# A change to a kernel

A Trainium2 kernel in Tile. Each change is traced through the code before it is run; then its result is given, and at the end why.

## The inputs

From the reference program:

~~~python
D_MODEL = 1024
BATCH = 1
SEQ = 512
DEPTH = 2
GRID_W = 64
CTX_LEN = 256
N_EVEN = (DEPTH + 1) // 2
N_ODD = DEPTH // 2
EPS = 1e-6
ML_HEADS = 4
ML_DK = 64
ML_DV = 128
ML_CHUNK = 64
SC_WIDTH = D_MODEL // 2
CONV_K = 3
HYB_SIZES = (ML_HEADS * ML_DK, ML_HEADS * ML_DK, ML_HEADS * ML_DV, ML_HEADS * ML_DV, 4 * ML_HEADS, SC_WIDTH, SC_WIDTH, SC_WIDTH)
HYB_IN = sum(HYB_SIZES)
HYB_OUT = ML_HEADS * ML_DV + SC_WIDTH
ATT_HEADS = 16
KV_HEADS = 4
HEAD_DIM = 64
ATT_IN = (ATT_HEADS + 2 * KV_HEADS) * HEAD_DIM
Q_BLOCK = 128
ROPE_THETA = 10000.0
MLP_HIDDEN = 4 * D_MODEL
MEM_LEN = 256
ROPE_THETA_2 = 500000.0
MLA_HEADS = 8
MLA_NOPE = 64
MLA_ROPE = 32
MLA_V = 64
MLA_Q_LORA = 384
MLA_KV_LORA = 256
DIFF_HEADS = 8
DIFF_D = 64
DIFF_ROT = DIFF_D // 4
MEM_HEADS = 4
MEM_HD = 128
N_BRANCH = 3
D_FF = 4 * D_MODEL
DEEPNORM_ALPHA = (2 * DEPTH) ** 0.25
DEEPNORM_BETA = (8 * DEPTH) ** -0.25
LN_EPS = 1e-5
MLA_OUT = MLA_HEADS * MLA_V
DIFF_QK = DIFF_HEADS * 2 * DIFF_D
def setup_inputs(seed=0):
    out = dict(first_inputs(seed))
    for name, value in second_inputs(seed + 1).items():
        if name != "x":
            out[name + "_2"] = value
    return out
def setup_inputs(seed=0):
    import zlib
    import numpy as np
    out = dict(_drawn_inputs(seed))
    spreads = {}
    factors = {'mlstm_norm_g': 5.931,
     'q_norm_g': 8.0,
     'k_norm_g': 8.0,
     'b_gate_2': 8.0,
     'mla_q_norm_2': 8.0,
     'mla_kv_norm_2': 8.0,
     'mla_w_uq_2': 3.527,
     'diff_lambda_2': 5.394,
     'diff_subln_2': 8.0}
    for name, (base, spread) in spreads.items():
        noise = np.random.default_rng([zlib.crc32(name.encode()), seed]).standard_normal(out[name].shape)
        drawn = base * np.exp(spread * noise) if base else spread * noise
        out[name] = __import__('jax').numpy.asarray(drawn.astype(out[name].dtype))
    for name, factor in factors.items():
        out[name] = (out[name] * factor).astype(out[name].dtype)
    return out
~~~

## The kernel

This version passes the check below. Parts that the changes do not touch are left out, as marked.

~~~python
import math
from contextlib import ExitStack
import numpy as np
import concourse.bass as bass
import concourse.tile as tile
from concourse import mybir
F32 = mybir.dt.float32
F32R = mybir.dt.float32r
I32 = mybir.dt.int32
AF = mybir.ActivationFunctionType
ALU = mybir.AluOpType
AX = mybir.AxisListType
PSUM = bass.MemoryType.PSUM
DRAM = bass.MemoryType.DRAM
P = 128
# ... lines 16 to 173 left out
def _axial():
# ... lines 175 to 181 left out
    return np.stack([c, s], 1).astype(np.float32)
def host_arrays(i):
# ... lines 184 to 188 left out
    return {
# ... lines 190 to 196 left out
        "cc": np.ascontiguousarray(np.stack([i["c"][0], i["c_ctx"]])),
# ... lines 198 to 259 left out
class Kern:
# ... lines 261 to 274 left out
    def pool(self, es, name, bufs=1, space=None, side=None):
# ... lines 276 to 281 left out
    def t(self, pool, shape, dt=F32, tag=None, bufs=None):
        self.n += 1
        kw = {}
        if bufs is not None:
            kw["bufs"] = bufs
        return pool.tile(shape, dt, tag=tag or f"t{self.n}", name=f"{tag or 't'}_{self.n}", **kw)
# ... lines 288 to 348 left out
        to = self.pos + 1
# ... lines 350 to 466 left out
    def rms_stats(self, s, pp, wk):
# ... lines 468 to 476 left out
        st = self.t(pp, [P, 512], tag="st", bufs=2)
        self.colsum(st, acc, s.n)
        return self.rsqrt(self.meanvar(st[:, :s.n // P], s.n // P, 1024, 1e-6), s.n // P)
    def rms_apply(self, s, r, A, B, pp, wk):
        bc = self.t(pp, [P, 512], tag="st", bufs=2)
        self.bcast(bc, r, s.n // P)
        for b in range(KB):
            x = self.tmp(wk, s.n)
            self.nc.vector.scalar_tensor_tensor(out=x, in0=s.X[:, b, s.sl], scalar=A[:, b:b + 1], in1=bc[:, :s.n], op0=ALU.mult, op1=ALU.mult)
# ... lines 486 to 494 left out
    def ln_part(self, s, g, b_, pp, wk, out=None):
# ... lines 496 to 501 left out
        st = self.t(pp, [P, 512], tag="st", bufs=2)
        self.colsum(st, acc, n)
        mu = self.meanvar(st[:, :n // P], n // P, 1024, 0.0)
        bc = self.t(pp, [P, 512], tag="st", bufs=2)
        self.bcast(bc, mu, n // P)
        acc2 = self.tmp(wk, n, "acc", 2)
        for b in range(KB):
            x = X[:, b, s.sl]
            nc.vector.tensor_tensor(out=x, in0=x, in1=bc[:, :n], op=ALU.subtract)
# ... lines 511 to 514 left out
        st = self.t(pp, [P, 512], tag="st", bufs=2)
        self.colsum(st, acc2, n)
        r = self.rsqrt(self.meanvar(st[:, :n // P], n // P, 1024, 1e-5), n // P)
        bc = self.t(pp, [P, 512], tag="st", bufs=2)
        self.bcast(bc, r, n // P)
        for b in range(KB):
            x = X[:, b, s.sl]
            y = self.tmp(wk, n)
            nc.vector.scalar_tensor_tensor(out=y, in0=x, scalar=g[:, b:b + 1], in1=bc[:, :n], op0=ALU.mult, op1=ALU.mult)
# ... lines 524 to 530 left out
        self.run(self.gemm(outs, w, c0, P, [src(s) for s in streams], ks))
# ... lines 532 to 542 left out
    def mlp(self, n1, n2, L, full, parts, pp, wk, nk, evac, after, mid=None):
# ... lines 544 to 585 left out
    def build(self):
        nc, ctx = self.nc, self.ctx
        self.cp = self.pool(ctx, "const")
        self.sm = self.pool(ctx, "small")
# ... lines 590 to 620 left out
    def layer0(self, es, er):
# ... lines 622 to 625 left out
        with ExitStack() as e1:
# ... lines 627 to 647 left out
            nc.scalar.activation(out=th, in_=cc, func=AF.Tanh, scale=0.5)
# ... lines 649 to 690 left out
        pp = self.pool(es, "ps1", bufs=2, space=PSUM)
# ... lines 692 to 713 left out
    def mixer(self, es, Hx, Hc):
        nc = self.nc
        pm = self.pool(es, "mix")
        pp = self.pool(es, "psm", bufs=2, space=PSUM)
# ... lines 718 to 724 left out
        gp = self.t(rp, [P, 6, 4, 36], tag="gp")
# ... lines 726 to 728 left out
        nc.gpsimd.memset(gp, 0.0)
# ... lines 730 to 734 left out
        def block(w):
            o = [self.t(pp, [P, 512], tag="pc", bufs=1)[:, :TC], self.t(pp, [P, 512], tag="px")]
# ... lines 737 to 741 left out
        for nm, dst, sc in (("hq", q, 0.125), ("hk", k, 1.0)):
            for j in range(2):
                self.run(block(self.weight(f"{nm}{j}")))
                for d, s in parts(dst[:, j, :], self._o):
                    nc.scalar.activation(out=d, in_=s, func=AF.Copy, scale=sc)
# ... lines 747 to 750 left out
        for half in range(2):
            ws = [self.weight(f"hv{half}_0"), self.weight(f"hv{half}_1")]
            for i, (act, sl) in enumerate(tok):
                o = self.t(pp, [P, 512], tag="px")
                self.run(self.gemm_tok(o[:, :264], ws, act, sl, [0, 4]))
                nc.scalar.copy(out=va[:, i, 2 * half:2 * half + 2, 0:128], in_=o[:, 0:256].rearrange("p (h d) -> p h d", h=2))
                nc.vector.tensor_copy(out=gp[:, i, 2 * half, 0:4], in_=o[:, 256:260])
                nc.vector.tensor_copy(out=gp[:, i, 2 * half + 1, 32:36], in_=o[:, 260:264])
# ... lines 759 to 763 left out
        def G():
            for j in range(4):
                for c in block(self.weight(f"ho{j}")):
                    yield c
                for d, s in parts(og[:, j, :], self._o):
                    nc.scalar.activation(out=d, in_=s, func=AF.Tanh, scale=0.5)
# ... lines 770 to 799 left out
        with ExitStack() as e2:
            self.weave(self.mlstm(e2, e_rows, rp, pm, pp, q, kz, va, ktm, gp, og), G(), 1.0)
# ... lines 802 to 806 left out
    def mlstm(self, es, e_rows, rp, pm, pp, q, kz, va, ktm, gp, og):
# ... lines 808 to 812 left out
        def rows(dst, kind, bias):
            for lo, hi, tag in ((0, 2, "ms"), (2, 6, "ms")):
                ps = self.t(pp, [P, 512], tag=tag)
                for i, j in enumerate(range(lo, hi)):
                    o = ps[:R, i * P:(i + 1) * P]
                    self.mm(o, gp[:, j, kind, :], ident, start=True, stop=False)
                    self.mm(o, gp[:, NAT_B[j], kind + 1, :], rev, start=False, stop=True)
# ... lines 820 to 823 left out
        nc.scalar.activation(out=C_, in_=C_, func=AF.Exp, scale=-1.0)
# ... lines 825 to 847 left out
        nc.scalar.activation(out=E_, in_=E_, func=AF.Exp, scale=-1.0)
# ... lines 849 to 874 left out
        st = self.t(pm, [P, 2, 5, 2, 129], tag="st")
        for j in range(5):
            for d in range(2):
# ... lines 878 to 885 left out
                if j == 0:
                    nc.scalar.copy(out=st[:, d, 0].rearrange("p a b -> p (a b)"), in_=ps[:, :258])
                else:
                    for pr in range(2):
                        nc.vector.scalar_tensor_tensor(out=st[:, d, j, pr, :], in0=st[:, d, j - 1, pr, :], scalar=gbc[:, 2 * d + pr, j:j + 1], in1=ps[:, pr * 129:(pr + 1) * 129], op0=ALU.mult, op1=ALU.add)
# ... lines 891 to 907 left out
        for c in range(6):
# ... lines 909 to 914 left out
            for d in range(2):
# ... lines 916 to 939 left out
                for h in range(4):
# ... lines 941 to 943 left out
                    if j > 0:
                        self.mm(o, qe[64 * i:64 * i + 64, pr, :], st[64 * i:64 * i + 64, d, j - 1, pr, :], start=False, stop=True)
# ... lines 946 to 964 left out
    def softmax(self, S, out, scale, ssum):
# ... lines 966 to 969 left out
        if scale != 1.0:
            nc.vector.tensor_scalar(out=nm[:, 1:2], in0=b, scalar1=scale, scalar2=None, op0=ALU.mult)
            b = nm[:, 1:2]
        nc.scalar.activation(out=out, in_=S, func=AF.Exp, bias=b, scale=scale, accum_out=ssum)
# ... lines 974 to 992 left out
    def layer1_kv(self, ea):
# ... lines 994 to 1004 left out
        if True:
            with ExitStack() as e1:
# ... lines 1007 to 1015 left out
                def kproj(j, act, d):
                    o = self.t(pp, [P, 512], tag="px")[:, :d.stop - d.start]
# ... lines 1018 to 1020 left out
                def vproj(i):
                    act, sl = tok[i]
                    o = self.t(pp, [P, 512], tag="px")
# ... lines 1024 to 1026 left out
                tok = [(Hc, slice(0, P)), (Hc, slice(P, 2 * P))] + [(Hx, slice(i * P, (i + 1) * P)) for i in range(4)]
                for j in range(2):
                    kproj(j, Hc, slice(0, TC))
                vproj(0)
                vproj(1)
                for j in range(2):
                    kproj(j, Hx, slice(TC, TA))
                def kprep(j):
                    kf, sq = kfs[j]
                    st = self.t(pp, [P, 512], tag="st", bufs=2)
                    self.colsum(st, sq, TA, self.cs("ind2"))
                    r = self.rsqrt(self.meanvar(st[:, :12], 12, 64, 1e-6), 12)
                    bc = [self.t(pp, [P, 512], tag="st", bufs=2), self.t(pp, [P, 512], tag="bc", bufs=1)]
                    rx = self.t(xp, [P, 12, 64], tag="rx", bufs=1)
                    nc.scalar.copy(out=rx, in_=r.rearrange("p (h o) -> p h o", o=1).to_broadcast([P, 12, 64]))
                    yield
                    for i in range(6):
                        b = bc[i >= 2]
                        i0 = i if i < 2 else i - 2
                        self.mm(b[:, i0 * P:(i0 + 1) * P], rx[:, 2 * i:2 * i + 2, :].rearrange("p h o -> p (h o)"), self.cs("ident"))
                    kg = self.vec("kg")
                    nc.vector.scalar_tensor_tensor(out=kf[:, :TC], in0=kf[:, :TC], scalar=kg, in1=bc[0][:, :TC], op0=ALU.mult, op1=ALU.mult)
                    nc.vector.scalar_tensor_tensor(out=kf[:, TC:], in0=kf[:, TC:], scalar=kg, in1=bc[1], op0=ALU.mult, op1=ALU.mult)
                    self.rope(xp, kf[:, TC:], P, tab[:, 0, :], tab[:, 1, :], mask, kf[:, TC:])
                    for i in range(2):
                        s, hd = slice(64 * i, 64 * i + 64), 2 * j + i
                        o_ = slice(64 - 64 * i, 128 - 64 * i)
                        nc.scalar.copy(out=K2[s, hd, :], in_=kf[s, :])
                        nc.scalar.copy(out=K2[o_, hd, :], in_=kf[s, :])
                        for d, e in ((s, nc.vector), (o_, nc.gpsimd)):
                            e.tensor_tensor(out=K3[d, hd, :], in0=kf[s, :], in1=K2[s, hd, :].bitcast(F32), op=ALU.subtract)
                    yield
                gens = [kprep(0), kprep(1)]
                for i in range(2, 6):
                    vproj(i)
                    next(gens[(i - 2) // 2])
    def layer1_att(self, ea):
        nc = self.nc
        Hx, K2, K3, V, tab, g8 = self.H, self.K2, self.K3, self.V, self.tab, self.g8
        mask = [i ^ 16 for i in range(32)]
        if True:
            op = self.pool(ea, "o1")
            O = (self.t(op, [P, KB, T], F32R, tag="Oh"), self.t(op, [P, KB, T], F32R, tag="Ol"))
            with ExitStack() as e2:
                ap = self.pool(e2, "att1")
                pp = self.pool(e2, "psa", bufs=2, space=PSUM)
                self.mark("l1 att")
                self.att1(ap, pp, O)
        self.O1 = O
        xp = self.er1 = ExitStack()
        xp = self.pool(self.er1, "xmid", side="right")
        X = self.X = self.t(xp, [P, KB, T], tag="X")
        nc.sync.dma_start(out=X, in_=self.xd)
        with ExitStack() as e2:
            nk = self.pool(e2, "nrm1")
            pp = self.pool(e2, "ps2", bufs=6, space=PSUM)
            self.more(e2, 3, "aout")
            AB = self.rms_cols(self.cp, 1, 1)
            full = [Stream(X, Hx, 0, T, "x")]
            parts = [Stream(X, Hx, 0, 256, "x"), Stream(X, Hx, 256, 512, "x")]
            self.mark("aout")
            self.proj8("aout", [(k, k) for k in range(KB)], lambda s: tuple(o_[:, :, s.sl] for o_ in O), full, parts, pp, lambda s, n, o: self.res1(s, n, o, 16),
                       lambda s: self.rms_apply(s, self.rms_stats(s, pp, nk), *AB[0], pp, nk))
    def att1(self, ap, pp, O):
        nc = self.nc
        Hx, K2, K3, V, tab, g8 = self.H, self.K2, self.K3, self.V, self.tab, self.g8
        mask = [i ^ 16 for i in range(32)]
        ident = self.cs("ident")
        N = 64
        W, px, qf, sq, rx, t1, t2, Q = {}, {}, {}, {}, {}, {}, {}, {}
        small = []
        def proj(g, k):
            if k == 0:
                px[g] = self.t(pp, [P, 512], tag="px", bufs=1)
            w = W[g]
            ah, al = Hx
            for x, (a, c) in enumerate(((w[0], ah), (w[0], al), (w[1], ah))):
                self.mm(px[g], a[:, k, :P], c[:, k, :], start=k == 0 and x == 0, stop=k == KB - 1 and x == 2)
        def evac(g):
            qf[g] = self.t(ap, [P, T], tag="qf", bufs=2)
            sq[g] = self.t(ap, [P, T], tag="rp1", bufs=1)
# ... lines 1108 to 1114 stand in the diff
            small.append(lambda: nc.vector.tensor_scalar(out=v, in0=st[:, :8], scalar1=1.0 / 64, scalar2=1e-6, op0=ALU.mult, op1=ALU.add))
            small.extend(ops)
            rx[g] = r
        def spread(g):
            r = rx[g]
# ... lines 1120 to 1126 stand in the diff
            nc.vector.scalar_tensor_tensor(out=qf[g], in0=qf[g], scalar=g8, in1=bc, op0=ALU.mult, op1=ALU.mult)
        def rope1(g):
            t1[g] = self.t(ap, [P, T], tag="rp1", bufs=1)
            t2[g] = self.t(ap, [P, T], tag="rp2", bufs=1)
            nc.vector.stream_shuffle(out=t2[g], in_=qf[g], mask=mask)
            nc.gpsimd.tensor_tensor(out=t2[g], in0=t2[g], in1=tab[:, 1, :], op=ALU.mult)
        def rope2(g):
            nc.vector.tensor_tensor(out=t1[g], in0=qf[g], in1=tab[:, 0, :], op=ALU.mult)
        def rope3(g):
            nc.gpsimd.tensor_tensor(out=qf[g], in0=t1.pop(g), in1=t2.pop(g), op=ALU.add)
        def stack(g, i):
            if i == 0:
                Q[g] = self.t(ap, [P, 2, T], F32R, tag="q2", bufs=2)
            q = Q[g]
            s, o_ = slice(64 * i, 64 * i + 64), slice(64 - 64 * i, 128 - 64 * i)
            nc.scalar.copy(out=q[s, i, :], in_=qf[g][s, :])
            nc.vector.tensor_tensor(out=q[o_, i, :], in0=qf[g][s, :], in1=q[s, i, :].bitcast(F32), op=ALU.subtract)
        def tick(n=1):
            for f in small[:n]:
                f()
            del small[:n]
        S, Pm, nm, ss, pt, os_, ot = {}, {}, {}, {}, {}, {}, {}
        def scores(i):
            b, u = i // 8, i % 4
            S[i] = self.t(pp, [P, 2, 512], tag="s")
            for kk in range(2):
                ks = slice(kk * 384, kk * 384 + 384)
                q = Q[b][:, i // 4 % 2, u * P:(u + 1) * P]
                self.mm(S[i][:, kk, :384], q, K2[:, b // 2, ks], start=True, stop=False)
                self.mm(S[i][:, kk, :384], q, K3[:, b // 2, ks], start=False, stop=True)
        def rowmax(i):
            nm[i] = self.t(self.sm, [P, 2], tag="nm", bufs=4)[:, 0:1]
            nc.vector.tensor_reduce(out=nm[i], in_=S[i][:, :, :384], axis=AX.XY, op=ALU.max, negate=True)
        def exp(i):
            Pm[i] = self.t(ap, [P, TA], tag="P", bufs=3)
            ss[i] = self.t(self.sm, [P, 1], tag="ssum", bufs=4)
            nc.scalar.activation(out=Pm[i].rearrange("p (a b) -> p a b", a=2), in_=S.pop(i)[:, :, :384], func=AF.Exp, bias=nm.pop(i), scale=1.0, accum_out=ss[i])
        def norm(i):
            r = ss.pop(i)
            nc.vector.reciprocal(out=r, in_=r)
            nc.gpsimd.tensor_tensor(out=Pm[i], in0=Pm[i], in1=r.to_broadcast([P, TA]), op=ALU.mult)
        def tr(i, hf):
            if i % 2 == 0:
                pt[i // 2, hf] = [self.t(ap, [P, 3, 256], F32R, tag=f"pt{x}", bufs=4) for x in "hl"]
            us = slice((i % 2) * P, (i % 2) * P + P)
            p = Pm[i] if hf == 0 else Pm.pop(i)
            self.transposed(pp, p[:, hf * 384:hf * 384 + 384], 3, *(x[:, :, us] for x in pt[i // 2, hf]))
        def av(p, hf):
            b, h4 = p // 4, p // 2
            if p % 2 == 0 and hf == 0:
                os_[h4] = self.t(pp, [P, 512], tag="o", bufs=1)
            o = os_[h4][:, (p % 2) * 256:(p % 2) * 256 + 256]
            x2 = pt.pop((p, hf))
            for kb in range(3):
                for x in range(2):
                    self.mm(o, V[:, 3 * hf + kb, b // 2, :], x2[x][:, kb, :], start=hf == 0 and kb == 0 and x == 0, stop=hf == 1 and kb == 2 and x == 1)
        def fin(h4):
            b, hh = h4 // 2, h4 % 2
            o = os_.pop(h4)
            tp = self.t(ap, [64, T], tag="otmp", bufs=1)
            nc.scalar.copy(out=tp, in_=o[64:128, :])
            if hh == 0:
                ot[0] = self.t(ap, [P, T], tag="ot", bufs=1)
            nc.vector.tensor_tensor(out=ot[0][64 * hh:64 * hh + 64, :], in0=o[0:64, :], in1=tp, op=ALU.add)
        for g in range(2):
            W[g] = self.weight(f"aq{g}")
            for k in range(KB):
                proj(g, k)
            if g == 0:
                evac(0)
                stat(0)
                tick(len(small))
                spread(0)
                scale(0)
                rope1(0)
                rope2(0)
                rope3(0)
                for i in range(2):
                    stack(0, i)
        W[2] = self.weight("aq2")
        with self.tc.manual_schedule():
            for i in range(N + 6):
                b, u = i // 8, i % 8
                g = b + 1
                gq, gp = g < 8, g + 1 < 8
                if i < N:
                    scores(i)
                if 0 <= i - 1 < N:
                    norm(i - 1)
                if i % 4 == 0 and 0 <= i // 4 - 2 < 16:
                    fin(i // 4 - 2)
                if i < N:
                    rowmax(i)
                if u == 0 and gq:
                    evac(g)
                tick()
# ... lines 1223 to 1254 stand in the diff
    def layer1_mlp(self, es):
        nc = self.nc
        X, H = self.X, self.H
        with self.er1:
            pp = self.pool(es, "ps3", bufs=6, space=PSUM)
            wk = self.pool(es, "mlp1")
            self.more(es, 3, "f1_1", "f2_1")
            full = [Stream(X, H, 0, T, "x")]
            parts = [Stream(X, H, 0, 256, "x"), Stream(X, H, 256, 512, "x")]
            def after(s):
                for b in range(KB):
                    self.split(H[0][:, b, s.sl], H[1][:, b, s.sl], X[:, b, s.sl])
            self.mlp("f1", "f2", 1, full, parts, pp, wk, wk, lambda s, n, o, e: self.res1(s, n, o, 40), after, mid=self.second_tables)
            if self.stop == "l1":
                nc.sync.dma_start(out=self.a["out"], in_=X)
    def stack_q(self, q, src):
        nc = self.nc
        for i in range(2):
            s, o_ = slice(64 * i, 64 * i + 64), slice(64 - 64 * i, 128 - 64 * i)
            nc.scalar.copy(out=q[s, i, :], in_=src[s, :])
            nc.vector.tensor_tensor(out=q[o_, i, :], in0=src[s, :], in1=q[s, i, :].bitcast(F32), op=ALU.subtract)
    def second_tables(self):
        nc = self.nc
        with ExitStack() as es:
            wk = self.pool(es, "tab")
            pi = self.t(wk, [P, T], I32, tag="pi")
            pf = self.t(wk, [P, T], tag="pf")
            a = self.t(wk, [P, T], tag="a")
            kk = self.t(wk, [P, T], tag="kk")
            u = self.t(wk, [P, T], tag="u")
            o = self.t(wk, [P, 4, T], tag="o")
            nc.sync.dma_start(out=pi, in_=self.a["pos"].to_broadcast([P, T]))
            nc.vector.tensor_copy(out=pf, in_=pi)
            magic = 12582912.0
            c1 = 6.28125
            c2 = float(np.float32(1.9340515136718750e-03))
            c3 = 2 * math.pi - c1 - c2
            ts = nc.vector.tensor_scalar
            for i in range(2):
                ts(out=a, in0=pf, scalar1=self.cs("inv", 2 * i, 2 * i + 1), scalar2=None, op0=ALU.mult)
                ts(out=kk, in0=a, scalar1=1.0 / (2 * math.pi), scalar2=None, op0=ALU.mult)
                ts(out=kk, in0=kk, scalar1=magic, scalar2=None, op0=ALU.add)
                ts(out=kk, in0=kk, scalar1=-magic, scalar2=None, op0=ALU.add)
                for c in (c1, c2, c3):
                    nc.vector.scalar_tensor_tensor(out=a, in0=kk, scalar=-c, in1=a, op0=ALU.mult, op1=ALU.add)
                for ph in range(2):
                    if ph == 1:
                        ts(out=a, in0=a, scalar1=math.pi / 2, scalar2=None, op0=ALU.add)
                    for sgn, op in ((1.0, ALU.is_gt), (-1.0, ALU.is_lt)):
                        ts(out=u, in0=a, scalar1=sgn * math.pi, scalar2=-sgn * 2 * math.pi, op0=op, op1=ALU.mult)
                        nc.vector.tensor_tensor(out=a, in0=a, in1=u, op=ALU.add)
                    ts(out=u, in0=a, scalar1=3.1415925, scalar2=-3.1415925, op0=ALU.min, op1=ALU.max)
                    nc.scalar.activation(out=o[:, 2 * i + 1 - ph, :], in_=u, func=AF.Sin)
                ts(out=o[:, 2 * i + 1, :], in0=o[:, 2 * i + 1, :], scalar1=self.cs("inv", 2 * i + 1, 2 * i + 2), scalar2=None, op0=ALU.mult)
            ts(out=o[:, 2, :], in0=o[:, 2, :], scalar1=self.cs("inv", 4, 5), scalar2=self.cs("inv", 5, 6), op0=ALU.mult, op1=ALU.add)
            nc.sync.dma_start(out=self.tabs, in_=o)
    def second(self, L):
        nc = self.nc
        H = self.H
        ks = [(k, k) for k in range(KB)]
        with ExitStack() as es:
            with ExitStack() as ep:
                pp = self.pool(ep, "pss", bufs=2, space=PSUM)
                newO = lambda p: [self.t(p, [P, 4, T], F32R, tag=f"O{x}") for x in "hl"]
                er = ep.enter_context(ExitStack())
                with ExitStack() as e1:
                    mp = self.pool(e1, "mla")
                    self.mark(f"s{L} mla proj")
                    st = self.mla_proj(L, mp, pp)
                    mgp = self.pool(es, "mgp", side="right")
                    mg = self.t(mgp, [P, KB, T], tag="mg")
                    lay = self.pool(er, "lay", side="right")
                    O_mla = newO(lay)
                    G = self.gate_pre(L, 0, mg, pp)
                    with ExitStack() as e2:
                        ap = self.pool(e2, "mlaa")
                        self.mark(f"s{L} mla att")
                        self.weave(self.mla_att(L, st, ap, pp, O_mla), G, 0.5)
                lay2 = self.pool(er, "lay2", side="right")
                O_mem = newO(lay2)
# ... lines 1335 to 1374 left out
    def mla_proj(self, L, mp, pp):
# ... lines 1376 to 1382 left out
        with ExitStack() as es:
# ... lines 1384 to 1395 left out
            def proj(j, w=None, sl=slice(0, T)):
                w = w or self.weight(f"c{L}_{j}")
                o = self.t(pp, [P, 512], tag="px")[:, :sl.stop - sl.start]
                self.run(self.gemm([o], w, 0, P, [tuple(h[:, :, sl] for h in H)], [(k, k) for k in range(KB)]))
                nc.scalar.copy(out=cf[:, j, sl], in_=o)
                which = j >= 3
                if j in (0, 3):
                    if sl.start == 0:
                        accs[which] = self.t(cp, [P, T], tag="acc", bufs=2)
                    nc.scalar.activation(out=accs[which][:, sl], in_=o, func=AF.Square)
                else:
                    s = self.t(cp, [P, T], tag="rp2", bufs=1)[:, sl]
                    nc.scalar.activation(out=s, in_=o, func=AF.Square)
                    nc.vector.tensor_tensor(out=accs[which][:, sl], in0=accs[which][:, sl], in1=s, op=ALU.add)
            def stat(which):
                st = self.t(pp, [P, 512], tag="t")
                self.colsum(st, accs[which], T)
                return self.rsqrt(self.meanvar(st[:, :4], 4, 256 if which else 384, 1e-6), 4)
            def apply(which, r):
                bc = self.t(pp, [P, 512], tag="t")
                self.bcast(bc, r, 4)
                for j in ((3, 4) if which else (0, 1, 2)):
                    g = self.vec(f"kvn{L}", j - 3) if which else self.vec(f"qn{L}", j)
                    nc.vector.scalar_tensor_tensor(out=cf[:, j, :], in0=cf[:, j, :], scalar=g, in1=bc, op0=ALU.mult, op1=ALU.mult)
                    self.split(cH[0][:, j, :], cH[1][:, j, :], cf[:, j, :])
            ws = [self.weight(f"c{L}_{j}") for j in range(3)]
            for sl in (slice(0, 256), slice(256, T)):
                for j in range(3):
                    proj(j, ws[j], sl)
            proj(3)
            rq = stat(False)
            proj(4)
            apply(False, rq)
            w = self.weight(f"kpe{L}")
            o = self.t(pp, [P, 512], tag="px")
# ... lines 1431 to 1440 left out
            for j in range(2):
                o = self.t(pp, [P, 512], tag="px")
                self.run(self.gemm([o], w, j * P, P, [cH], q3))
                self.rope(cp, o, P, tab[:, 0, :], tab[:, 1, :], mask, qp[:, j, :])
            rk = stat(True)
            for i in range(2):
                w = self.weight(f"uq{L}_{i}")
                for j in range(2):
                    o = self.t(pp, [P, 512], tag="px")
# ... lines 1450 to 1454 left out
            for j in range(4):
                o = self.t(pp, [P, 512], tag="px")
# ... lines 1457 to 1459 left out
            for i in range(4):
                o = self.t(pp, [P, 512], tag="px")
# ... lines 1462 to 1464 left out
    def mla_att(self, L, st, ap, pp, O):
        nc = self.nc
        qn, qp, kn, K, V = st
        Q = [[self.t(ap, [P, T], F32R, tag=f"Q{e}{x}") for x in "hl"] for e in range(2)]
        scale = 96 ** -0.5
# ... lines 1470 to 1507 left out
        for i in range(n + 4):
            if i < n:
# ... lines 1510 to 1518 left out
                self.softmax(S, Pm, scale, ss)
# ... lines 1520 to 1532 left out
    def gate_pre(self, L, b, mg, pp):
        nc = self.nc
        for n in range(8):
            w = self.weight(f"g{L}_{8 * b + n}")
            o = self.t(pp, [P, 512], tag="px")
            yield from self.gemm([o], w, 0, P, [self.H], [(k, k) for k in range(KB)])
            self.tanh_gate(L, b, n, o, mg[:, n, :])
    def tanh_gate(self, L, b, n, o, dst):
        hb = self.t(self.sm, [P, 1], tag="hb", bufs=2)
        self.nc.vector.tensor_scalar(out=hb, in0=self.vec(f"bg{L}", 8 * b + n), scalar1=0.5, scalar2=None, op0=ALU.mult)
        self.nc.scalar.activation(out=dst, in_=o, func=AF.Tanh, bias=hb, scale=0.5)
    def wb0(self, L, O, mg, pp):
        nc = self.nc
        yield ("need", f"mq{L}")
        for q in range(4):
            w = self.weight(f"wb0_{L}_{q}")
            for i in range(2):
                n = 2 * q + i
                o = self.t(pp, [P, 512], tag="px")
                yield from self.gemm([o], w, i * P, P, [O], [(k, k) for k in range(4)])
                nc.vector.scalar_tensor_tensor(out=mg[:, n, :], in0=mg[:, n, :], scalar=1.0, in1=o, op0=ALU.add, op1=ALU.mult)
    def branch(self, L, b, Os, mg, pp, wk, M=None):
        nc = self.nc
        for q in range(4):
            ts = []
            for i in range(2):
                n = 2 * q + i
                w = self.weight(f"g{L}_{8 * b + n}")
                o = self.t(pp, [P, 512], tag="px")
# ... lines 1562 to 1566 left out
            for i in range(2):
# ... lines 1568 to 1570 left out
                o = self.t(pp, [P, 512], tag="px")
# ... lines 1572 to 1576 left out
                if M:
                    nc.scalar.activation(out=M[0][:, n, :], in_=mg[:, n, :], func=AF.Copy, scale=0.5)
                    nc.vector.scalar_tensor_tensor(out=M[1][:, n, :], in0=mg[:, n, :], scalar=0.5, in1=M[0][:, n, :].bitcast(F32), op0=ALU.mult, op1=ALU.subtract)
    def mem_att(self, L, mp, pp, O):
# ... lines 1581 to 1590 left out
        for h in range(4):
            w = self.weight(f"mq{L}_{h}")
            o = self.t(pp, [P, 512], tag="px")
# ... lines 1594 to 1596 left out
        scale = 128 ** -0.5
# ... lines 1598 to 1620 left out
        for i in range(8 + 3):
            if i < 8:
# ... lines 1623 to 1633 left out
                nc.vector.tensor_scalar(out=nm, in0=nm, scalar1=scale, scalar2=None, op0=ALU.mult)
                Pm = self.t(mp, [P, 2, 256], tag="P", bufs=3)
                for u in range(2):
                    nc.scalar.activation(out=Pm[:, u, :], in_=S[:, u, :], func=AF.Exp, bias=nm[:, u:u + 1], scale=scale, accum_out=ss[:, u:u + 1])
# ... lines 1638 to 1645 left out
    def diff_side(self, L, dp, pp, O_mem, mg):
# ... lines 1647 to 1653 left out
        def qk(h):
# ... lines 1655 to 1659 left out
            for nm in ("dq", "dk"):
                w = self.weight(f"{nm}{L}_{h}")
                o = self.t(pp, [P, 512], tag="px")
# ... lines 1663 to 1676 left out
        def pair(p):
# ... lines 1678 to 1682 left out
            for i in range(4):
                o = self.t(pp, [P, 512], tag="px")
# ... lines 1685 to 1694 left out
    def diff_att(self, L, ap, pp, newO):
# ... lines 1696 to 1707 left out
        scale = 0.125
# ... lines 1709 to 1736 left out
        def stat(h):
            st = self.t(pp, [P, 512], tag="t")
            self.colsum(st, on[h][1], T)
            on[h].append(self.rsqrt(self.meanvar(st[:, :4], 4, 128, 1e-5), 4))
        def fin(h):
            ot, sq, r = on.pop(h)
            bc = self.t(pp, [P, 512], tag="t")
            self.bcast(bc, r, 4)
            nc.vector.scalar_tensor_tensor(out=ot, in0=ot, scalar=sg, in1=bc, op0=ALU.mult, op1=ALU.mult)
# ... lines 1746 to 1748 left out
        for i in range(n + 6):
            if i < n:
# ... lines 1751 to 1762 left out
                for m in range(2):
# ... lines 1764 to 1767 left out
                    self.softmax(S, Pm, scale, ss[:, m:m + 1])
# ... lines 1769 to 1778 left out
                if u == 3:
                    add(i + 4, lambda h=h: stat(h))
# ... lines 1781 to 1808 left out
~~~

## The check

Each version is built for the chip and then run in the instruction-level simulator with its race detector on. The run must end, and the outputs must be finite and agree with the reference within bounds. A version can fail by a data race, a semaphore race, a deadlock, NaN or inf, wrong values, a read of memory that it has not written, or a refusal by the build. The simulator fills memory that was never written with NaN and refuses most reads of bytes that still belong to an earlier tile. Tile gives a tile its slot at its first write; tiles of one tag take their slots in the order in which the code first writes them, while other ready work may be reordered; a deadlock over slots is found when the kernel is built. The race detector takes semaphore waits and drains, with what follows from them, as order. Queue order serves between TensorE's matmuls and transposes, except in the row-tile case below; on another engine it does not order a compute instruction's write after an earlier compute instruction's read, whatever the distance. It also counts as data races, when nothing orders them, two engines on one PSUM bank and 32-partition quadrant, reads included; two matmuls from different row tiles of one tiling mode into one bank and quadrant; and two Pool instructions in which different Q7 cores both read or both write the same 16 partitions, the cores being counted from each operand's start partition. A wait on an engine's compute instruction covers its earlier compute instructions. Most reads of SBUF or PSUM bytes last written under another tensor's name are refused, padding included.

## Change 1, to the kernel above

~~~diff
--- before.py
+++ after.py
@@ -1108,7 +1108,7 @@
             nc.scalar.copy(out=qf[g], in_=px[g])
             nc.scalar.activation(out=sq[g], in_=px.pop(g), func=AF.Square)
         def stat(g):
-            st = self.t(pp, [P, 512], tag="t")
+            st = self.t(pp, [P, 512], tag="px", bufs=1)
             self.colsum(st, sq.pop(g), T, self.cs("ind2"))
             v = self.t(self.sm, [P, 32], F32, tag="var", bufs=2)[:, :8]
             r, ops = self.rsqrt_ops(v, 8)
@@ -1120,7 +1120,7 @@
             rx[g] = self.t(ap, [P, T], tag="rp2", bufs=1)
             nc.scalar.copy(out=rx[g].rearrange("p (h o) -> p h o", o=64), in_=r.rearrange("p (h o) -> p h o", o=1).to_broadcast([P, 8, 64]))
         def scale(g):
-            bc = self.t(pp, [P, 512], tag="t")
+            bc = self.t(pp, [P, 512], tag="px", bufs=1)
             r = rx.pop(g)
             for i in range(4):
                 self.mm(bc[:, i * P:(i + 1) * P], r[:, i * P:(i + 1) * P], ident)
@@ -1223,32 +1223,34 @@
                 for hf in range(2):
                     if 0 <= i - 2 < N:
                         tr(i - 2, hf)
-                    tick()
+                    tick(2)
                 if i < N:
                     exp(i)
-                if u == 4 and b:
+                if u == 7 and b:
                     self.split(O[0][:, b - 1, :], O[1][:, b - 1, :], ot[0], eng=nc.gpsimd)
-                if gp:
-                    proj(g + 1, u)
+                if gq and u == 6:
+                    stack(g, 0)
+                    stack(g, 1)
                 if gq and u == 0:
                     stat(g)
-                if gq and u == 4:
-                    tick(len(small))
-                    spread(g)
+                if gq and u == 3:
+                    scale(g)
+                if gp and u >= 4:
+                    proj(g + 1, 2 * u - 8)
+                    proj(g + 1, 2 * u - 7)
                 if 0 <= i - 4 < N:
                     av((i - 4) // 2, i % 2)
                 if gq and u == 4:
-                    scale(g)
-                if gq and u == 5:
                     rope1(g)
                     rope2(g)
-                if gq and u == 6:
+                if gq and u == 5:
                     rope3(g)
-                    stack(g, 0)
-                    stack(g, 1)
-                if u == 2 and g + 2 < 8:
+                if u == 1 and g + 2 < 8:
                     W[g + 2] = self.weight(f"aq{g + 2}")
                 tick()
+                if gq and u == 2:
+                    tick(len(small))
+                    spread(g)
     def res1(self, s, n, o, c):
         x = s.X[:, n, s.sl]
         self.nc.vector.scalar_tensor_tensor(out=x, in0=o, scalar=self.mods[:, 1, 0, c + n:c + n + 1], in1=x, op0=ALU.mult, op1=ALU.add)
~~~

### Trace

1. The diff, in order.
- `stat`: `st` moves from PSUM tag "t" to tag "px" with bufs=1.
- `scale`: `bc` moves the same way.
- Inside the `hf` loop, `tick()` becomes `tick(2)`, which affects only how many of the queued small operations are issued at each call.
- `self.split(O[0][:, b - 1, :], ... ot[0])` moves from `u == 4 and b` to `u == 7 and b`.
- `proj(g + 1, u)` at each u becomes two calls, `2 * u - 8` and `2 * u - 7`, for u >= 4.
- `stack(g, 0)`, `stack(g, 1)` stay at u == 6 but move earlier in the iteration.
- `spread` moves from u == 4 to the end of u == 2, `scale` from 4 to 3, `rope1`/`rope2` from 5 to 4, `rope3` from 6 to 5.
- The fetch of `W[g + 2]` moves from u == 2 to u == 1.

2. PSUM space. In pool "psa", "s" is [P, 2, 512] fp32, two banks in two slots, so 4 banks; "o" has 1 and "px" has 1. If `transposed` still uses "t", as its `pp` argument suggests (its body is left out), that tag has 2. The total is at most the previous 8, since no tag gains a slot.

3. Can the single "px" slot deadlock? Before the loop the first writes go px[0], st(0), bc(0), px[1]. px[0] is last read by the two ScalarE lines of `evac(0)`, which precede `stat(0)`. st(0) is read by the first queued lambda, and `tick(len(small))` issues it before `scale(0)`. bc(0) is read by the `scalar_tensor_tensor` inside `scale(0)`, before `proj(1, 0)` opens px[1]. Every last reader precedes the next first write.

4. The same slot inside the loop, b = 0, g = 1. At i = 0, `evac(1)` reads px[1], then `stat(1)` writes st, and the closing `tick()` issues the lambda that reads st. At i = 3, `scale(1)` writes and reads bc. At i = 4, `proj(2, 0)` and `proj(2, 1)` open px[2]; i = 5, 6, 7 add k = 2,3, 4,5 and 6,7. At i = 8, `evac(2)` reads it. For the k range: 2*4-8 = 0 to 2*7-7 = 7, so all eight blocks, with start at k = 0 and stop at k = 7 = KB - 1 (D_MODEL is 1024, P is 128). At b = 6, g = 7: `gp` is false, and st(7), bc(7) are the last px tiles. The slot chain is acyclic.

5. The SBUF tags. "rp1" with one slot: sq[g] is written at u = 0 and read by `colsum` at u = 0; t1[g] is first written in `rope2` at u = 4 and read in `rope3` at u = 5; the next sq comes at the following u = 0. "rp2": rx[g] is written at the end of u = 2 and read by the matmuls of `scale` at u = 3; t2[g] is written at u = 4 and read at u = 5. Each handover follows the last read of its predecessor.

6. Does `spread` see a finished r? `tick(len(small))` at the end of u = 2 empties the list before `spread(g)` runs, however many operations `tick(2)` had already issued. Only `stat` appends to `small`. It closes there.

7. Q. `stack(g, ·)` at u = 6 reads qf[g] after `rope3(g)` at u = 5 of the earlier iteration. Scores of block b = g begin at the next u = 0 and read `Q[b]`, already written. "q2" has two slots; Q[g - 2] was last read at the end of block g - 2. The operands and engines are those of the same lines as before, so legality is unchanged.

8. Weights. `W[g + 2]` is fetched at u = 1 while `W[g + 1]` still has readers at u = 4 to 7. Formerly it was fetched at u = 2 with readers of `W[g + 1]` remaining at u = 3 to 7. In both layouts W[g + 1] and W[g + 2] coexist and W[g] is finished. The body of `weight` is left out; the order of its calls is unchanged.

9. Does the moved `split` meet the right `ot[0]`? `fin(i // 4 - 2)` runs at i % 4 == 0. For b = 1: i = 8 gives fin(0), which opens ot[0] and writes rows 0 to 63; i = 12 gives fin(1), rows 64 to 127. At i = 15, u = 7, the split fills `O[..][:, 0, :]`. fin(2) at i = 16 opens the next "ot" tile after that reader. A middle trip, b = 4: fin(6) at 32, fin(7) at 36, split of index 3 at 39. These are in order.

10. The last trip of the same line. The loop is `for i in range(N + 6)` with N = 64, so i runs 0 to 69. For b = 8, i is 64 to 69 and u is 0 to 5. fin(14) runs at i = 64 and fin(15) at i = 68, where 68 // 4 - 2 = 15 < 16. The old condition `u == 4 and b` was met at i = 68 and wrote `O[..][:, 7, :]`. The new condition `u == 7 and b` would need i = 71, which the range does not reach. The splits therefore run at i = 15, 23, 31, 39, 47, 55, 63: seven times, for indices 0 to 6.

11. Is index 7 written elsewhere? The diff shows the loop's tail through to `def res1`: the last lines are `tick()` and the u == 2 block, and nothing follows the loop. In `layer1_att`, `O` is created as two fresh tiles "Oh" and "Ol" of [P, KB, T] in pool "o1", with no memset, and `att1` is the only writer printed. So the eighth 512-column block of both tiles stays unwritten.

12. Who reads it? `self.proj8("aout", [(k, k) for k in range(KB)], lambda s: tuple(o_[:, :, s.sl] for o_ in O), ...)` contracts over k = 0 to 7, so TensorE reads `Oh[:, 7, :]` and, by the same tuple, `Ol`. Those bytes are either never-written memory or still belong to an earlier tile at that address; the check counts either as an unwritten read. NaN would only be its consequence.

13. Weighing. The px sharing, the tag handovers and the reordered rope steps all close, so neither a cycle over slots nor a race is visible. The missing eighth split is certain on every schedule, since it is a matter of the loop bound. The forecast is a refused or unwritten read of block 7 of O in the "aout" projection.

Verdict before the run: it reads memory that it has not written, or goes out of bounds (chance of passing: 3 in 100).

### Result

The version read memory that it had not written, or went out of bounds.

~~~text
RuntimeError: Attempt to read data for sbuf tensor Oh_1409_9072 (id: 1037) accessed memory that's potentially conflicting with
  - rx_1405_9013 (line 287, 
~~~

## Trying a fix

Steps 10 and 11 found this fault. `Oh_1409_9072` is the "Oh" tile of `layer1_att`. Its unwritten block 7 still holds bytes of `rx_1405_9013`, an earlier tile, likely the "rx" of `kprep`; line 287 is the `return` of `t`. The message is cut there.

~~~diff
--- before.py
+++ after.py
@@ -1227,5 +1227,5 @@
                 if i < N:
                     exp(i)
-                if u == 7 and b:
+                if b and u == (7 if b < 8 else 4):
                     self.split(O[0][:, b - 1, :], O[1][:, b - 1, :], ot[0], eng=nc.gpsimd)
                 if gq and u == 6:
~~~

The split now runs at i = 15, 23, up to 63, and again at i = 68, after `fin(15)` in that iteration has filled rows 64 to 127 of `ot[0]`. All eight blocks of both tiles are then written, once each. No tile or slot is added. The remaining risk is a second fault in the shared "px" slot or the moved rope steps that the refused read hid; both chains close on the printed code, so it weighs little. Chance of passing: 93 in 100.

The patched version passed the check.

The run confirms that the missing eighth split was the fault, and that the shared "px" slot and the moved rope steps pass beside it; the patched version was not run on a chip. The patch cures the fault, since block 7 now receives its values. Only the last split returns to u == 4; for b = 1 to 7 it stays at u == 7. No other place in the printed code needs the same mend.

## Why change 1 failed

The rule comes from the check's text: most reads of SBUF or PSUM bytes last written under another tensor's name are refused. "aout" contracts over all eight blocks, so each needs its split. Before the change, `u == 4 and b` was met at i = 68, inside the drain of six trips, right after `fin(15)`.

A chip would be harmed too (not run): by the code, the projection would multiply stale bytes in the eighth block.

The trace in hindsight. Step 10 decided it: the recount gives the same seven splits, and a needed i = 71 outside 0 to 69. Steps 11 and 12 carry it to the "aout" read. Of step 12's two cases, never-written memory or bytes of an earlier tile, the message shows the latter.

Step 5 is short of a premise: "rp1" and "rp2" are also used by g = 0 before the loop, which it does not trace. Step 2 rested on `transposed` and step 8 on `weight`, both left out. The patched version keeps the one-slot "px" everywhere, so the sharing that steps 3 and 4 traced passed.

To carry over. When a condition in a software-pipelined loop moves to a later phase, work out its last required trip and compare it with the loop bound, because a short drain may never reach that phase.
